# A change to a kernel

A Trainium2 kernel in Tile. Each change is traced through the code before it is run; then its result is given, and at the end why.

## The inputs

From the reference program:

~~~python
D_MODEL = 1024
BATCH = 1
SEQ = 2048
DEPTH = 1
CHUNK = 64
N_LEFT_CHUNKS = 8
HEAD_DIM = 64
D_ATT = 3 * D_MODEL // 8
D_RET = 3 * D_MODEL // 8
D_CONV = D_MODEL - D_ATT - D_RET
D_MIX = D_ATT + D_CONV + D_RET
H_ATT = D_ATT // HEAD_DIM
H_RET = D_RET // HEAD_DIM
CONV_K = 31
REL_CLIP = 128
D_FF = 4 * D_MODEL
D_PLE = 256
ROPE_THETA = 10000.0
EPS = 1e-6
SPLIT_SIZES = [D_ATT, D_ATT, D_ATT, 2 * D_CONV, D_RET, D_RET, D_RET, D_RET]
D_IN = sum(SPLIT_SIZES)
kernel_name = "hymba_style_chunk_causal_hybrid_trunk"
_first_inputs = setup_inputs
_narrow_inputs = setup_inputs
~~~

The reference program's inputs, by name, type and shape:

~~~text
x: float32 [1, 2048, 1024]
p: float32 [1, 1, 2048, 256]
norm_mix_g: float32 [1, 1024]
w_in: float32 [1, 1024, 3200]
qn_g: float32 [1, 64]
kn_g: float32 [1, 64]
rel_bias: float32 [1, 6, 257]
conv_w: float32 [1, 31, 256]
conv_b: float32 [1, 256]
conv_ln_g: float32 [1, 256]
conv_ln_b: float32 [1, 256]
conv_pw_w: float32 [1, 256, 256]
conv_pw_b: float32 [1, 256]
ret_gn_g: float32 [1, 384]
w_o: float32 [1, 1024, 1024]
norm_ffn_g: float32 [1, 1024]
w1: float32 [1, 1024, 4096]
w2: float32 [1, 4096, 1024]
norm_ple_g: float32 [1, 1024]
w_pg: float32 [1, 1024, 1024]
w_ple: float32 [1, 256, 1024]
~~~

## The kernel

This version passes the check below.

~~~python
import math
from contextlib import ExitStack
import numpy as np
import concourse.bass as bass
import concourse.tile as tile
from concourse import mybir
from concourse.masks import make_identity
from concourse._compat import with_exitstack
F32 = mybir.dt.float32
F32R = mybir.dt.float32r
AF = mybir.ActivationFunctionType
ALU = mybir.AluOpType
AX = mybir.AxisListType
P = 128
D = 1024
S = 2048
T = 512
NB = S // T
NT = T // P
KT = D // P
HD = 64
NH = 6
NPAIR = NH // 2
NTAP = 31
DC = 256
DFF = 4096
EPS = 1e-6
UNIT = 1024
HALF = 512
AHEAD = 2500
LATE = -1000
AT, RT = (2, 4, 6), (3, 5, 7)
WOA = [(j, k) for ks in ((0, 1, 2, 3), (4, 5)) for j in range(2) for k in ks] + [(j, k) for j in range(2, KT) for k in range(6)]
@with_exitstack
def trunk(ctx, tc, a, out):
    nc = tc.nc
    V, A, G = nc.vector, nc.scalar, nc.gpsimd
    clk, posn = [0.0], [0.0]
    class PE:
        @staticmethod
        def matmul(o, x, y, start, stop):
            n = y.shape[-1]
            if y.dtype == F32R:
                clk[0] += max(n, 240) / 2200.0 * x.shape[0] / P
            else:
                clk[0] += max(4 * n * x.shape[-1] / P, 240) / 2200.0
            tc.keep_in_program_order(nc.tensor.matmul(o, x, y, start=start, stop=stop))
        @staticmethod
        def transpose(o, x, i):
            clk[0] += 240 / 2200.0
            tc.keep_in_program_order(nc.tensor.transpose(o, x, i))
    cpool = ctx.enter_context(tc.tile_pool(name="const", bufs=1))
    sp = ctx.enter_context(tc.tile_pool(name="sp", bufs=1))
    dram = ctx.enter_context(tc.tile_pool(name="dram", bufs=1, space=bass.MemoryType.DRAM))
    kept, seen = {}, {}
    ps = ctx.enter_context(tc.tile_pool(name="ps", bufs=1, space=bass.MemoryType.PSUM))
    def ctile(name, shape, src=None, dt=F32):
        t = cpool.tile(shape, dt, tag=name, name=name)
        if src is not None:
            nc.sync.dma_start(t, src)
        return t
    def stile(tag, bufs, shape, name=None, dt=F32):
        return sp.tile(list(shape), dt, tag=tag, name=name or tag, bufs=bufs)
    def rawt(name):
        return stile("raw", 2, [P, UNIT], name)
    def big(name, slot):
        return stile(f"big{slot}", 1, [P, 8, T], name, F32R)
    def anat(name):
        return stile("anat", 5, [P, 256], name)
    def rnat(name):
        return stile("rnat", 4, [P, 512], name)
    def etmp(name):
        return stile("et", 4, [P, 256], name)
    def tmp(name, n):
        return stile("t", 4, [P, n], name)
    def kv(name, shape=(P, 512), dt=F32):
        return stile("kv", 17, shape, name, dt)
    def cv(name, dt=F32, n=T):
        return stile("cv", 5, [P, n], name, dt)
    cnt = [0]
    def accb():
        return ps.tile([P, 512], F32, tag="acc", name="acc", bufs=2)
    def sb2(name):
        return ps.tile([P, 1024], F32, tag="s", name=name, bufs=2)
    def wide():
        cnt[0] += 1
        return accb() if cnt[0] % 4 < 2 else sb2("w")[:, :512]
    def rbank(name):
        return ps.tile([P, 512], F32, tag="r", name=name, bufs=1)
    def pob(name):
        return ps.tile([P, T], F32, tag="po", name=name, bufs=1)
    def f(t):
        return t.bitcast(F32)
    def wtile():
        return stile("w", 6, [P, 2, 2, HALF], "w", F32R)
    def wsplit(w, x, n, eng):
        A.activation(w[:, 0, :n], x, AF.Copy)
        eng.tensor_tensor(w[:, 1, :n], x, f(w[:, 0, :n]), ALU.subtract)
    def wstage(key, u, n=HALF):
        d = kept[key] = dram.tile([P, 2, 2, n], F32, tag="k_" + key, name="k_" + key)
        nc.sync.dma_start(d, f(u)[:, :, :, :n])
    def wunit(name, i, n=HALF):
        key = name + "_".join(map(str, i))
        seen[key] = seen.get(key, 0) + 1
        with tc.high_priority(offset=AHEAD):
            u = wtile()
            if key in kept:
                nc.sync.dma_start(f(u)[:, :, :, :n], kept[key])
            else:
                raw = rawt("raw")
                nc.sync.dma_start(raw[:, : 2 * n], a[name][i])
                for c in range(2):
                    wsplit(u[:, c], raw[:, c * n : c * n + n], n, V)
        if key not in kept and seen[key] == (2 if name == "w2" or key in ("wc0", "wc1") else 1):
            wstage(key, u, n)
        return [u[:, 0], u[:, 1]]
    def wnat(name, p, n=HALF):
        ws = [w for i in range(4) for w in wunit(name, (p, i), n)]
        return lambda k: (ws[k][:, 0, :n], ws[k][:, 1, :n])
    def wstat(name, i):
        return blocks(wunit(name, (i,)))
    def blocks(ws):
        return lambda k: tuple(ws[k // 4][:, i, (k % 4) * P : (k % 4) * P + P] for i in range(2))
    def cost(n):
        return 3 * n / 2400.0
    def stream(name, *i):
        got = {}
        def blk(n):
            if n // 8 not in got:
                got.clear()
                got[n // 8] = wunit(name, (*i, n // 8))
            return tuple(got[n // 8][n % 8 // 4][:, s, (n % 4) * P : (n % 4) * P + P] for s in range(2))
        return blk
    def mm3s(o, x, y, start, stop):
        c = cost(o.shape[-1]) / 3
        PE.matmul(o, x[0], y[0], start=start, stop=False)
        yield c
        PE.matmul(o, x[0], y[1], start=False, stop=False)
        yield c
        PE.matmul(o, x[1], y[0], start=False, stop=stop)
    def gemm(items, nk, lag, lhs, rhs, n, evac):
        items = list(items)
        banks = {}
        for step in range((len(items) - 1) * lag + nk):
            for i, it in enumerate(items):
                k = step - i * lag
                if 0 <= k < nk:
                    if k == 0:
                        banks[i] = accb()
                    yield from mm3s(banks[i][:, :n], lhs(it, k), rhs(it, k), k == 0, k == nk - 1)
                    if k == nk - 1:
                        evac(it, banks.pop(i))
                    yield cost(n) / 3
    def tok(xh, xl, k0=0):
        return lambda t, k: (xh[:, k0 + k, t * P : t * P + P], xl[:, k0 + k, t * P : t * P + P])
    def rstd(o, var, n):
        G.tensor_tensor(o, var, nhalf[:, :n], ALU.pow)
    def split_tr(b, hi, lo, scale):
        A.activation(hi, b, AF.Copy, scale=scale)
        V.scalar_tensor_tensor(lo, b, scale, f(hi), ALU.mult, ALU.subtract)
    def stat_steps(w, nk, hi, lo, o, n):
        for k in range(nk):
            yield from mm3s(o, w(k), (hi(k), lo(k)), k == 0, k == nk - 1)
            yield cost(n) / 3
    def low_last(w, nk, hi, lo, o, n):
        c = cost(n) / 3
        for k in range(nk):
            for i in range(2):
                PE.matmul(o, w(k)[i], hi(k), start=(k + i == 0), stop=False)
                yield c
        for k in range(nk):
            PE.matmul(o, w(k)[0], lo(k), start=False, stop=(k == nk - 1))
            yield c
    def sumsq(halves, junk, ss, t):
        for j in range(2):
            A.activation(junk[j], halves[j], AF.Square, scale=1.0 / 32.0, accum_out=ss[:, 2 * t + j : 2 * t + j + 1])
    def meansq(ss, c=0, n=NT):
        v = ss[:, : 2 * NT].rearrange("p (t j) -> p t j", j=2)[:, c : c + n]
        o = ss[:, 2 * NT + c : 2 * NT + c + n]
        V.scalar_tensor_tensor(o, v[:, :, 1], EPS, v[:, :, 0], ALU.add, ALU.add)
        return o
    def rms_split(j, gidx, x, sq):
        h = cur["h"][j]
        g = ng[:, gidx, j : j + 1]
        A.activation(x[0][:, j], h, AF.Copy, scale=g)
        V.scalar_tensor_tensor(x[1][:, j], h, g, f(x[0][:, j]), ALU.mult, ALU.subtract)
        if j == 0:
            A.activation(sq, h, AF.Square)
        else:
            q = tmp("q", T)
            A.activation(q, h, AF.Square)
            V.tensor_tensor(sq, sq, q, ALU.add)
    def rms_rstd(r):
        b = rbank("ms")
        sq = cur["sq"]
        for t in range(NT):
            PE.matmul(b[:, t : t + 1], sq[:, t * P : t * P + P], ones, start=True, stop=True)
        v = stile("rms", 2, [P, 2 * NT])
        V.tensor_scalar(v[:, :NT], b[:, :NT], 1.0 / D, EPS, ALU.mult, ALU.add)
        rstd(v[:, NT:], v[:, :NT], NT)
        yield
        bcast(v[:, NT:], r)
        yield
    def bcast(v, r):
        b = rbank("rb")
        for t in range(NT):
            PE.transpose(b[:, t * P : t * P + P], v[:, t : t + 1].to_broadcast([P, P]), ident)
        A.activation(r, b[:, :T], AF.Copy)
    cur = {}
    W = dict(qk=5.0, st=4.5, ts=2.0, vo=1.6, r0=3.5, r1=2.4, r2=1.8, r3=11, c1=3.5, c2=2.6, c3=0.6)
    def xnorm(blk):
        xh, xl = big("xh", 0), big("xl", 1)
        cur["x"] = xh, xl
        tk = slice(blk * T, blk * T + T)
        ss = stile("xss", 1, [P, 44])
        def stats(t):
            x = [rnat("xs") for _ in range(2)]
            with tc.high_priority(offset=AHEAD):
                for j in range(2):
                    nc.sync.dma_start(x[j], a["x"][blk * T + t * P : blk * T + t * P + P, j * 512 : j * 512 + 512])
            sumsq(x, x, ss, t)
        for k in range(KT):
            raw = rnat("xraw") if blk else kv("xraw")
            with tc.high_priority(offset=AHEAD):
                nc.sync.dma_start(raw, a["xT"][k][:, tk])
            split_tr(raw, xh[:, k], xl[:, k], ng[:, 0, k : k + 1])
            if blk == 0:
                with tc.high_priority(offset=LATE):
                    q = tmp("q", T) if k else kv("sq0")
                    A.activation(q, raw, AF.Square)
                    if k:
                        V.tensor_tensor(sq, sq, q, ALU.add)
                    else:
                        sq = q
            yield
        r = ss[:, 12:16]
        if blk:
            for t in range(NT):
                stats(t)
                yield
            rstd(r, meansq(ss), NT)
        else:
            b = rbank("ms")
            for t in range(NT):
                PE.matmul(b[:, t : t + 1], sq[:, t * P : t * P + P], ones, start=True, stop=True)
            V.tensor_scalar(ss[:, 8:12], b[:, :NT], 1.0 / D, EPS, ALU.mult, ALU.add)
            rstd(r, ss[:, 8:12], NT)
        rk = ss[:, 16:40].rearrange("p (t n) -> p t n", n=NH)
        V.tensor_tensor(rk, kdec.unsqueeze(1).to_broadcast([P, NT, NH]),
                        r.unsqueeze(2).to_broadcast([P, NT, NH]), ALU.mult)
        rh = ss[:, 40:44]
        V.tensor_scalar(rh, r, 0.5, None, ALU.mult)
        cur["r"], cur["rk"], cur["rh"] = r, rk, rh
        yield
    def conv_proj(blk):
        xh, xl = cur["x"]
        hi, lo = (lambda k: xh[:, k]), (lambda k: xl[:, k])
        gls = []
        def sigmoid(b):
            sig = tmp("sig", T)
            V.tensor_tensor(sig, b, cur["R"], ALU.mult)
            A.activation(sig, sig, AF.Tanh, scale=0.5)
            V.scalar_tensor_tensor(sig, sig, 1.0, cur["R"], ALU.add, ALU.mult)
            return sig
        def glu(c, b, sig):
            gl = cv("gl", n=T + NTAP - 1)
            V.tensor_copy(gl[:, : NTAP - 1], hist[:, c])
            V.scalar_tensor_tensor(gl[:, NTAP - 1 :], b, 0.5, sig, ALU.mult, ALU.mult)
            V.tensor_copy(hist[:, c], gl[:, T:])
            gls.append(gl)
        if blk == 0:
            ss = [sb2("cvp") for _ in range(2)]
            bs = [s[:, i * 512 : i * 512 + 512] for s in ss for i in range(2)]
            for i in range(4):
                yield from stat_steps(cur["w"][i], KT, hi, lo, bs[i], T)
        else:
            for c in range(2):
                if c == 0:
                    cur["R"] = cv("R")
                    bcast(cur["r"], cur["R"])
                b = accb()
                yield from stat_steps(wstat("wc", 2 * c), KT, hi, lo, b, T)
                sig = sigmoid(b)
                b = accb()
                yield from stat_steps(wstat("wc", 2 * c + 1), KT, hi, lo, b, T)
                glu(c, b, sig)
        def rest():
            if blk == 0:
                cur["R"] = cv("R")
                bcast(cur["r"], cur["R"])
                yield
                for c in range(2):
                    glu(c, bs[2 * c + 1], sigmoid(bs[2 * c]))
            ys = []
            with tc.high_priority(offset=LATE):
                for c in range(2):
                    gl = gls[c]
                    y = cv("y")
                    V.tensor_scalar(y, gl[:, :T], cw[:, c, 0:1], cvec[:, 0, c : c + 1], ALU.mult, ALU.add)
                    for j in range(1, NTAP):
                        V.scalar_tensor_tensor(y, gl[:, j : j + T], cw[:, c, j : j + 1], y, ALU.mult, ALU.add)
                    ys.append(y)
            cur["ys"] = ys
            yield
        if blk:
            for _ in rest():
                pass
        else:
            cur["rest"] = rest
    def pw_tile():
        pww = stile("rat", 1, [P, 2, 2 * DC], "pww", F32R)
        if "pw" in kept:
            nc.sync.dma_start(f(pww), kept["pw"])
        else:
            raw = tmp("pwraw", 512)
            nc.sync.dma_start(raw, a["pw"])
            A.activation(pww[:, 0], raw, AF.Copy)
            V.tensor_tensor(pww[:, 1], raw, f(pww[:, 0]), ALU.subtract)
            kept["pw"] = dram.tile([P, 2, 2 * DC], F32, tag="k_pw", name="k_pw")
            nc.sync.dma_start(kept["pw"], f(pww))
        return pww
    def consts():
        for t, n in ((gng, "ret_gn_g"), (rmask, "rmask"), (geps, "geps"), (gstate, "gstate")):
            nc.sync.dma_start(t, a[n])
        yield
    def conv_mix():
        ys, pww = cur["ys"], pw_tile()
        mh, ml = mix()
        z = [cv("z") for _ in range(2)]
        for u in range(2):
            b = rbank("cvt")
            b2 = b.rearrange("p (t n) -> p t n", n=DC)
            s6 = stile("s6", 2, [P, 20])
            for i in range(2):
                t = 2 * u + i
                for c in range(2):
                    PE.transpose(b2[:, i, c * P : c * P + P], ys[c][:, t * P : t * P + P], ident)
            for i in range(2):
                V.bn_stats(s6[:, 6 * i : 6 * i + 6], b2[:, i])
                V.bn_aggr(s6[:, 12 + 2 * i : 14 + 2 * i], s6[:, 6 * i : 6 * i + 6])
            mv = s6[:, 12:16].rearrange("p (t c) -> p t c", c=2)
            V.tensor_scalar(s6[:, 16:18], mv[:, :, 1], EPS, None, ALU.add)
            rstd(s6[:, 18:20], s6[:, 16:18], 2)
            for i in range(2):
                V.tensor_scalar(z[u][:, i * DC : i * DC + DC], b2[:, i], s6[:, 12 + 2 * i : 13 + 2 * i],
                                s6[:, 18 + i : 19 + i], ALU.subtract, ALU.mult)
            yield W["c1"]
        hl = []
        for c in range(2):
            b = rbank("cvb")
            for t in range(NT):
                PE.transpose(b[:, t * P : t * P + P], z[t // 2][:, (t % 2) * DC + c * P : (t % 2) * DC + c * P + P], ident)
            u = tmp("u", T)
            A.activation(ys[c], b, AF.Tanh, bias=cvh[:, 1, c : c + 1], scale=cvh[:, 0, c : c + 1])
            A.activation(u, b, AF.Identity, bias=cvh[:, 1, c : c + 1], scale=cvh[:, 0, c : c + 1])
            V.scalar_tensor_tensor(ys[c], ys[c], 1.0, u, ALU.add, ALU.mult)
            yh, yl = cv("yh", F32R), cv("yl", F32R)
            A.activation(yh, ys[c], AF.Copy)
            V.tensor_tensor(yl, ys[c], f(yh), ALU.subtract)
            hl.append((yh, yl))
            yield W["c2"]
        yield W["c3"]
        for c in range(2):
            b = rbank("cpw")
            w = lambda k: tuple(pww[:, i, k * DC + c * P : k * DC + c * P + P] for i in range(2))
            for k in range(2):
                for _ in mm3s(b, w(k), hl[k], k == 0, k == 1):
                    yield 0
                yield 0
            bias = cvec[:, 3, c : c + 1]
            A.activation(mh[:, c], b, AF.Identity, bias=bias)
            V.scalar_tensor_tensor(ml[:, c], b, bias, f(mh[:, c]), ALU.add, ALU.subtract)
            yield W["c2"]
    def att_proj(p):
        xh, xl = cur["x"]
        r = cur["r"]
        nats = [None] * NT
        v = kv("v", (P, NT, P))
        cur["an", p], cur["v", p] = nats, v
        def evac(t, b):
            n = anat("an")
            raw, sq = etmp("qk"), etmp("sq")
            rt = r[:, t : t + 1]
            A.activation(raw, b[:, :256], AF.Copy, scale=rt)
            A.activation(v[:, t], b[:, 256:384], AF.Copy, scale=rt)
            A.activation(sq, raw, AF.Square)
            ss = stile("ass", 4, [P, 12])
            V.tensor_reduce(ss[:, 0:4], sq.rearrange("p (g d) -> p g d", d=HD), AX.X, ALU.add)
            V.tensor_scalar(ss[:, 4:8], ss[:, 0:4], 1.0 / HD, EPS, ALU.mult, ALU.add)
            rstd(ss[:, 8:12], ss[:, 4:8], 4)
            V.tensor_tensor(n.rearrange("p (g d) -> p g d", d=HD), raw.rearrange("p (g d) -> p g d", d=HD),
                            ss[:, 8:12].unsqueeze(2).to_broadcast([P, 4, HD]), ALU.mult)
            nats[t] = n
        rhs = wnat("wa", p, 384)
        yield from gemm(range(NT), KT, 5, tok(xh, xl), lambda t, k: rhs(k), 384, evac)
    def mix():
        if "m" not in cur:
            cur["m"] = big("mh", 2), big("ml", 3)
        return cur["m"]
    def att_mix(p):
        nats, v = cur["an", p], cur["v", p]
        kprev, vprev = kvc[p]
        hs = slice(0, HD), slice(HD, P)
        q = [kv("q", dt=F32R) for _ in range(2)]
        k = [kv("k", dt=F32R) for _ in range(2)]
        b = sb2("qkT")
        for j in range(2):
            for t in range(NT):
                PE.transpose(b[:, j * T + t * P : j * T + t * P + P], nats[t][:, j * P : j * P + P], ident)
        for j, (x, gain) in enumerate(((q, qg), (k, kg))):
            split_tr(b[:, j * T : j * T + T], x[0], x[1], gain[:, 0:1])
        yield W["qk"]
        rs = stile("rs", 2, [P, 16])
        bias = []
        for h in range(2):
            bt = stile("bias", 2, [P, 640])
            with tc.high_priority(offset=200):
                nc.sync.dma_start(bt, a["bias"][2 * p + h])
            bias.append(bt)
        po = pob("po")
        def scores(t):
            x = slice(t * P, t * P + P)
            ss = [sb2("sc") for _ in range(2)]
            c0 = t * P if kprev is not None else 512
            c1 = 512 + (t + 1) * P
            segs = [(k, 0, 512, c1 - 512)]
            if kprev is not None:
                segs.append((kprev, c0, c0, 512 - c0))
            for kk, ko, so, n in segs:
                for i, (a_, b_) in enumerate(((0, 0), (0, 1), (1, 0))):
                    for h in range(2):
                        PE.matmul(ss[h][:, so : so + n], q[a_][hs[h], x], kk[b_][hs[h], ko : ko + n],
                                  start=(i == 0), stop=(i == 2))
            n = c1 - c0
            out = []
            for h, s in enumerate(ss):
                pt = tmp("pt", 640)
                nm = stile("nm", 3, [P, 1])
                V.tensor_tensor_reduce(pt[:, :n], s[:, c0:c1], bias[h][:, 640 - n :], -1.0, 3e38,
                                       ALU.add, ALU.min, nm[:, 0:1])
                A.activation(pt[:, :n], pt[:, :n], AF.Exp, bias=nm[:, 0:1], scale=-1.0,
                             accum_out=rs[:, 2 * t + h : 2 * t + h + 1])
                out.append((s, pt, c0 // P, n // P))
            return out
        def trans(t, h, s, pt, g0, nch):
            n = nch * P
            for c in range(nch):
                PE.transpose(s[:, c * P : c * P + P], pt[:, c * P : c * P + P], ident)
            pT = tmp("pT", 640)
            if h == 0:
                A.activation(pT[:, :n], s[:, :n], AF.Copy)
            else:
                V.tensor_copy(pT[:, :n], s[:, :n])
            return pT
        def values(t, pT, g0, nch):
            for c in range(nch):
                g = g0 + c
                vv = vprev[:, g] if g < 4 else v[:, g - 4]
                for h in range(2):
                    hr = slice(h * HD, h * HD + HD)
                    PE.matmul(po[hr, t * P : t * P + P], vv[:, hr], pT[h][:, c * P : c * P + P],
                              start=(c == 0), stop=(c == nch - 1))
        sc = []
        def both(t):
            sc[:] = scores(t)
            return clk[0] + W["st"]
        rdy = both(0)
        pT = span = None
        for t in range(NT):
            yield rdy - clk[0]
            if t:
                values(t - 1, pT, *span)
            pT = [trans(t, h, *sc[h]) for h in range(2)]
            span = sc[0][2:]
            yield W["ts"]
            if t < NT - 1:
                rdy = both(t + 1)
        V.reciprocal(rs[:, 8:16], rs[:, 0:8])
        rb = tmp("rb", T).rearrange("p (t n) -> p t n", n=P)
        V.tensor_copy(rb.rearrange("p t (h d) -> p (t h) d", d=HD),
                      rs[:, 8:16].unsqueeze(2).to_broadcast([P, 8, HD]))
        yield W["vo"]
        b = sb2("rT")
        for i in range(NT):
            PE.transpose(b[:, i * P : i * P + P], rb[:, i], ident)
        rT = tmp("rT", T)
        A.activation(rT, b[:, :T], AF.Copy)
        values(NT - 1, pT, *span)
        yield 0
        kvc[p] = k, v
        mh, ml = mix()
        V.tensor_tensor(rT, po, rT, ALU.mult)
        A.activation(mh[:, AT[p]], rT, AF.Copy)
        V.tensor_tensor(ml[:, AT[p]], rT, f(mh[:, AT[p]]), ALU.subtract)
        yield 0
    def ret_proj(blk, p):
        xh, xl = cur["x"]
        r, rk = cur["r"], cur["rk"]
        if p == 0:
            cs = cur["cs"] = stile("cs", 1, [P, NT, 96])
            with tc.high_priority(offset=200):
                nc.sync.dma_start(cs, a["rope"][blk])
        cs = cur["cs"]
        nats = [None] * NT
        cur["rn", p] = nats
        def evac(t, b):
            n = rnat("rn")
            raw, rb = etmp("rqk"), etmp("rb")
            rt = r[:, t : t + 1]
            A.activation(raw, b[:, :256], AF.Copy, scale=rt)
            for h in range(2):
                x = slice(256 + h * HD, 256 + h * HD + HD)
                A.activation(n[:, x], b[:, x], AF.Copy, scale=rk[:, t, 2 * p + h : 2 * p + h + 1])
            A.activation(n[:, 384:], b[:, 384:], AF.Copy, scale=cur["rh"][:, t : t + 1])
            bc = lambda x, m: x.unsqueeze(1).to_broadcast([P, m, 32])
            r4 = raw.rearrange("p (g s d) -> p g s d", s=2, d=32)
            b4 = rb.rearrange("p (g s d) -> p g s d", s=2, d=32)
            V.tensor_tensor(b4[:, :, 0], r4[:, :, 1], bc(cs[:, t, 32:64], 4), ALU.mult)
            V.tensor_tensor(b4[:, :, 1], r4[:, :, 0], bc(cs[:, t, 64:], 4), ALU.mult)
            V.tensor_tensor(n[:, :256].rearrange("p (g d) -> p g d", d=32), raw.rearrange("p (g d) -> p g d", d=32),
                            bc(cs[:, t, :32], 8), ALU.mult)
            V.tensor_tensor(n[:, :256], n[:, :256], rb, ALU.add)
            e = etmp("e")[:, :P]
            A.activation(e, n[:, 384:], AF.Tanh)
            V.scalar_tensor_tensor(n[:, 384:], e, 1.0, n[:, 384:], ALU.add, ALU.mult)
            nats[t] = n
        rhs = wnat("wr", p)
        yield from gemm(range(NT), KT, 5, tok(xh, xl), lambda t, k: rhs(k), 512, evac)
    def ret_mix(p):
        ns = cur["rn", p]
        hrs = slice(0, HD), slice(HD, P)
        now, nxt = st[p]
        st[p].reverse()
        b = rbank("rkv")
        for t in range(NT):
            PE.matmul(b[:, t * P : t * P + P], ns[t][:, P : 2 * P], ns[t][:, 256:384], start=True, stop=True)
        states = [now] + stm + [nxt]
        for t in range(NT):
            for hr in hrs:
                V.scalar_tensor_tensor(states[t + 1][hr, hr], states[t][hr, hr], gstate[hr, p : p + 1],
                                       b[hr, t * P + hr.start : t * P + hr.stop], ALU.mult, ALU.add)
        yield W["r0"]
        b = rbank("rqT")
        for t in range(NT):
            PE.transpose(b[:, t * P : t * P + P], ns[t][:, :P], ident)
        qT = stile("rq", 1, [P, T])
        for h, hr in enumerate(hrs):
            V.tensor_copy(qz[hr, :, h], b[hr].rearrange("p (t n) -> p t n", n=P))
        A.activation(qT, b, AF.Copy)
        yield W["r1"]
        b = rbank("rkT")
        for t in range(NT):
            PE.transpose(b[:, t * P : t * P + P], ns[t][:, P : 2 * P], ident)
        kT = stile("rk", 1, [P, T])
        A.activation(kT, b, AF.Copy)
        yield W["r1"]
        at = stile("rat", 1, [P, NT, 2 * P])
        mask = rmask[:, 2 * p : 2 * p + 2].rearrange("p h n -> p (h n)").unsqueeze(1).to_broadcast([P, 2, 2 * P])
        for u in range(2):
            b = rbank("rsc")
            for i in range(2):
                t = 2 * u + i
                PE.matmul(b[:, i * 256 : i * 256 + 256], kT[:, t * P : t * P + P],
                          qz[:, t].rearrange("p h n -> p (h n)"), start=True, stop=True)
            V.tensor_tensor(at[:, 2 * u : 2 * u + 2], b.rearrange("p (t n) -> p t n", n=256), mask, ALU.mult)
            yield W["r2"]
        b = rbank("rout")
        for t in range(NT):
            PE.matmul(b[:, t * P : t * P + P], qT[:, t * P : t * P + P], states[t], start=True, stop=False)
            for h in range(2):
                PE.matmul(b[:, t * P + h * HD : t * P + h * HD + HD], at[:, t, h * P : h * P + P],
                          ns[t][:, 256 + h * HD : 256 + h * HD + HD], start=False, stop=(h == 1))
        o = stile("ro", 1, [P, T])
        A.activation(o, b, AF.Copy)
        g6 = stile("g6", 1, [P, 80])
        mv = g6[:, 48:64].rearrange("p (g c) -> p g c", c=2)
        for g in range(8):
            V.bn_stats(g6[:, 6 * g : 6 * g + 6], o[:, g * HD : g * HD + HD])
            V.bn_aggr(g6[:, 48 + 2 * g : 50 + 2 * g], g6[:, 6 * g : 6 * g + 6])
        V.tensor_tensor(g6[:, 64:72].rearrange("p (t h) -> p t h", h=2), mv[:, :, 1].rearrange("p (t h) -> p t h", h=2),
                        geps[:, 2 * p : 2 * p + 2].unsqueeze(1).to_broadcast([P, NT, 2]), ALU.add)
        rstd(g6[:, 72:80], g6[:, 64:72], 8)
        o3 = o.rearrange("p (g d) -> p g d", d=HD)
        V.tensor_tensor(o3, o3, mv[:, :, 0].unsqueeze(2).to_broadcast([P, 8, HD]), ALU.subtract)
        V.tensor_tensor(o3, o3, g6[:, 72:80].unsqueeze(2).to_broadcast([P, 8, HD]), ALU.mult)
        for t in range(NT):
            x = slice(t * P, t * P + P)
            V.tensor_tensor(o[:, x], o[:, x], ns[t][:, 384:], ALU.mult)
        yield W["r3"]
        mh, ml = mix()
        b = rbank("roT")
        for t in range(NT):
            PE.transpose(b[:, t * P : t * P + P], o[:, t * P : t * P + P], ident)
        split_tr(b, mh[:, RT[p]], ml[:, RT[p]], gng[:, p : p + 1])
        yield 0
    def wo_a(blk):
        mh, ml = mix()
        tk = slice(blk * T, blk * T + T)
        h = cur["h"] = [kv("h") for _ in range(KT)]
        with tc.high_priority(offset=AHEAD):
            for j in range(KT):
                nc.sync.dma_start(h[j], a["xT"][j][:, tk])
        w = stream("w_oa")
        banks = {}
        for i, (j, k) in enumerate(WOA):
            if k == 0:
                banks[j] = accb()
            yield from mm3s(banks[j], w(i), (mh[:, k], ml[:, k]), k == 0, k == 5)
            if k == 5:
                with tc.high_priority(offset=60):
                    V.tensor_tensor(h[j], h[j], banks.pop(j), ALU.add)
            yield cost(T) / 3
    def wo_b():
        mh, ml = mix()
        h = cur["h"]
        x = cur["x2"] = big("xh", 0), big("xl", 1)
        sq = cur["sq"] = rnat("sq")
        cur["r2"] = None
        w = stream("w_ob")
        for j in range(KT):
            b = wide()
            for k in range(2):
                yield from mm3s(b, w(2 * j + k), (mh[:, 6 + k], ml[:, 6 + k]), k == 0, k == 1)
                if k == 1:
                    with tc.high_priority(offset=60):
                        V.tensor_tensor(h[j], h[j], b, ALU.add)
                    rms_split(j, 1, x, sq)
                yield cost(T) / 3
        del cur["m"]
    def norm2():
        r = cv("r2")
        for _ in rms_rstd(r):
            yield
        cur["r2"] = r
    def ffn1(g):
        hid = cur["hid", g] = big("hid", 2 + g % 2)
        xh, xl = cur["x2"]
        held = []
        def evac(j, b):
            r = tmp("r", T)
            s = tmp("s", T)
            V.scalar_tensor_tensor(r, b, 0.0, cur["r2"], ALU.max, ALU.mult)
            A.activation(hid[:, j], r, AF.Square)
            A.activation(s, r, AF.Square)
            V.tensor_tensor(hid[:, 4 + j], s, f(hid[:, j]), ALU.subtract)
        for j in range(4):
            b = wide()
            steps = (low_last if g == j == 0 else stat_steps)(wstat("w1", 4 * g + j), KT, lambda k: xh[:, k], lambda k: xl[:, k], b, T)
            for c in steps:
                while held and cur["r2"] is not None:
                    evac(*held.pop(0))
                yield c
            held.append((j, b))
        while held:
            evac(*held.pop(0))
    def ffn2(g, last):
        h, hid = cur["h"], cur["hid", g]
        if last:
            x = cur["x3"] = big("xh", 0), big("xl", 1)
            sq = cur["sq"] = cv("sq")
        w = stream("w2", g)
        for j in range(KT):
            b = wide()
            for k in range(4):
                yield from mm3s(b, w(4 * j + k), (hid[:, k], hid[:, 4 + k]), k == 0, k == 3)
                if k == 3:
                    V.tensor_tensor(h[j], h[j], b, ALU.add)
                    if last:
                        rms_split(j, 2, x, sq)
                yield cost(T) / 3
    def late():
        x = cur["x3"] = big("xh", 2), big("xl", 3)
        sq = cur["sq"] = rnat("sq")
        for j in range(KT):
            rms_split(j, 2, x, sq)
            yield
    def late_rstd():
        cur["r3"] = stile("ro", 1, [P, T], "r3")
        yield from rms_rstd(cur["r3"])
    def ple_load(blk):
        pt = cur["pt"] = []
        with tc.high_priority(offset=AHEAD):
            for k in range(2):
                raw = tmp("praw", T)
                nc.sync.dma_start(raw, a["pT"][k][:, blk * T : blk * T + T])
                ph, pl = f(rnat("ph")).bitcast(F32R), f(rnat("pl")).bitcast(F32R)
                A.activation(ph, raw, AF.Copy)
                V.tensor_tensor(pl, raw, f(ph), ALU.subtract)
                pt.append((ph, pl))
        yield
    def gate(blk, half):
        xh, xl = cur["x3"]
        h = cur["h"]
        tk = slice(blk * T, blk * T + T)
        pt = cur["pt"]
        w = stream("w_g", half)
        held = []
        for i in range(4):
            j = 4 * half + i
            end = blk == NB - 1 and j == KT - 1
            ws = [w(10 * i + k) for k in range(10)]
            for x in (slice(0, T // 2), slice(T // 2, T)) if end else (slice(0, T),):
                n = x.stop - x.start
                gt = tmp("gate", T)[:, :n]
                o = None
                for k in (*range(2), *range(2, 10)) if j == 0 else (*range(2, 10), *range(2)):
                    if k == 0:
                        o = e = sb2("ple")[:, :n]
                    elif k == 2:
                        o = b = accb()[:, :n]
                    y = pt[k] if k < 2 else (xh[:, k - 2], xl[:, k - 2])
                    yield from mm3s(o, ws[k], (y[0][:, x], y[1][:, x]), k in (0, 2), k in (1, 9))
                    if k == 9:
                        V.tensor_tensor(gt, b, cur["r3"][:, x], ALU.mult)
                        A.activation(gt, gt, AF.Tanh, scale=0.5)
                    if k == (9 if j == 0 else 1):
                        V.scalar_tensor_tensor(gt, gt, 1.0, e, ALU.add, ALU.mult)
                        V.scalar_tensor_tensor(h[j][:, x], gt, 0.5, h[j][:, x], ALU.mult, ALU.add)
                        held.append((out[j * P : j * P + P, blk * T + x.start : blk * T + x.stop], h[j][:, x]))
                    if held and (end or k == 6):
                        nc.sync.dma_start(*held.pop())
                    yield cost(n) / 3
        while held:
            nc.sync.dma_start(*held.pop())
    kvc = [(None, None)] * NPAIR
    ng_ = DFF // 512
    segs, start = [], {}
    total = [0.0]
    def seg(name, gen, c):
        start[name] = (total[0], c)
        segs.append(gen)
        total[0] += c
    cP, cA = 32 * cost(512), 32 * cost(384)
    for b in range(NB):
        seg(("conv", b), lambda b=b: conv_proj(b), cP)
        if b:
            for half in range(2):
                seg(("gate", b - 1, half), lambda b=b, half=half: gate(b - 1, half), cP + 8 * cost(512))
        for p in range(NPAIR):
            seg(("ap", b, p), lambda p=p: att_proj(p), cA)
            seg(("rp", b, p), lambda b=b, p=p: ret_proj(b, p), cP)
        seg(("woa", b), lambda b=b: wo_a(b), 48 * cost(512))
        seg(("wob", b), wo_b, 16 * cost(512))
        seg(("g1", b, 0), lambda: ffn1(0), cP)
        for g in range(ng_):
            if g + 1 < ng_:
                seg(("g1", b, g + 1), lambda g=g: ffn1(g + 1), cP)
            seg(("g2", b, g), lambda b=b, g=g: ffn2(g, g == ng_ - 1 and b == NB - 1), cP)
    for half in range(2):
        seg(("gate", NB - 1, half), lambda half=half: gate(NB - 1, half), cP + 8 * cost(512))
    tasks = []
    AS, RS, RT0, CS, CE, RE, LE, LF, NE, NF, GE, GF, AS0, CS0, CE0 = 0.4, 0.35, 0.09, 0.4, 0.5, 0.95, 0.4, 0.7, 0.4, 0.55, 0.16, 0.22, 0.4, 0.5, 0.5
    def at(name, frac):
        s, c = start[name]
        return s + frac * c
    def spread(n, t0, t1):
        return [t0 + (t1 - t0) * i / (n - 1) for i in range(n)]
    def place(gen, ts):
        tasks.append([ts, gen, None])
    chains = [[], []]
    def chain(i, gen, start, end):
        chains[i].append([start, end, gen, None, 0.0])
    L = NB - 1
    place(lambda: first, [at(("conv", 0), 0.9)])
    place(lambda: cur["rest"](), [at(("ap", 0, 0), 0.03), at(("ap", 0, 0), 0.07)])
    place(consts, [at(("rp", 0, 0), 0.3)])
    for b in range(NB):
        if b:
            place(lambda b=b: xnorm(b), spread(13, at(("g2", b - 1, 6), 0.05), at(("g2", b - 1, 7), 0.95)))
            place(late, spread(8, at(("conv", b), 0.01), at(("conv", b), LE)))
            place(lambda b=b: ple_load(b - 1), [at(("conv", b), 0.3)])
            place(late_rstd, [at(("conv", b), LF), at(("conv", b), LF + 0.28)])
        for p in range(NPAIR):
            nxt = ("rp", b, p + 1) if p < 2 else ("wob", b)
            chain(0, lambda p=p: att_mix(p), at(("rp", b, p), AS if b or p else AS0), at(nxt, AS if p < 2 else 0.0))
            chain(1, lambda p=p: ret_mix(p), at(("ap", b, p + 1), RS) if p < 2 else at(("woa", b), RT0),
                  at(nxt, RE if p < 2 else 0.0))
            if p == 0:
                chain(1, conv_mix, at(("ap", b, 1), CS0), at(("rp", b, 2), CE0))
        place(norm2, [at(("g1", b, 0), NE), at(("g1", b, 0), NF)])
    place(lambda: ple_load(L), [at(("g2", L, 7), 0.0)])
    place(late_rstd, [at(("gate", L, 0), GE), at(("gate", L, 0), GF)])
    def advance(pos):
        posn[0] = pos
        for t in list(tasks):
            while t[0] and t[0][0] <= pos:
                t[0].pop(0)
                if t[2] is None:
                    t[2] = t[1]()
                next(t[2], None)
            if not t[0]:
                for _ in t[2]:
                    pass
                tasks.remove(t)
        for c in chains:
            while c and c[0][0] <= pos:
                t = c[0]
                if t[1] > pos and clk[0] < t[4]:
                    break
                if t[3] is None:
                    t[3] = t[2]()
                try:
                    d = next(t[3])
                    t[4] = clk[0] + d + 0.01
                except StopIteration:
                    c.pop(0)
    with tc.high_priority(offset=AHEAD):
        nhalf = ctile("nhalf", [P, 8])
        G.memset(nhalf, -0.5)
        ng = ctile("ng", [P, 3, KT])
        ident = ctile("ident", [P, P])
        make_identity(nc, ident)
        ones = ctile("ones", [P, 1])
        A.activation(ones, nhalf[:, 0:1], AF.Copy, scale=-2.0)
        kdec = ctile("kdec", [P, NH], a["kdec"])
    first = xnorm(0)
    raw = rawt("raw")
    u = wtile()
    with tc.high_priority(offset=3 * AHEAD):
        nc.sync.dma_start(ng, a["norm_g"])
    for c in range(2):
        with tc.high_priority(offset=AHEAD):
            next(first)
        x = slice(c * HALF, c * HALF + HALF)
        with tc.high_priority(offset=2 * AHEAD):
            nc.sync.dma_start(raw[:, x], a["wc"][0][:, x])
        with tc.high_priority(offset=AHEAD):
            wsplit(u[:, c], raw[:, x], HALF, V)
    seen["wc0"] = 1
    cur["w"] = [blocks([u[:, 0], u[:, 1]])]
    for k in range(2, KT):
        next(first)
        if k == 3:
            cur["w"].append(wstat("wc", 1))
    cur["w"] += [wstat("wc", i) for i in (2, 3)]
    qg = ctile("qg", [P, 1], a["qn_g"])
    V.tensor_scalar(qg, qg, HD ** -0.5, None, ALU.mult)
    kg = ctile("kg", [P, 1], a["kn_g"])
    cw = ctile("cw", [P, 2, NTAP], a["conv_w"])
    cvec = ctile("cvec", [P, 4, 2], a["cvec"])
    cvh = ctile("cvh", [P, 2, 2])
    V.tensor_scalar(cvh, cvec[:, 1:3], 0.5, None, ALU.mult)
    gng = ctile("gng", [P, NPAIR])
    rmask = ctile("rmask", [P, NH, P])
    geps = ctile("geps", [P, NH])
    gstate = ctile("gstate", [P, NPAIR])
    hist = ctile("hist", [P, 2, NTAP - 1])
    G.memset(hist, 0.0)
    qz = ctile("qz", [P, NT, 2, P])
    G.memset(qz, 0.0)
    st = []
    for p in range(NPAIR):
        st.append([ctile(f"st{p}{i}", [P, P]) for i in range(2)])
        for x in st[p]:
            G.memset(x, 0.0)
    stm = [ctile(f"stm{i}", [P, P]) for i in range(NT - 1)]
    for x in stm:
        G.memset(x, 0.0)
    pos = 0.0
    for gen in segs:
        for c in gen():
            pos += c
            advance(pos)
    advance(1e9)
def _consts():
    pos = np.arange(S, dtype=np.float32)
    inv = np.float32(10000.0) ** (-np.arange(0, HD, 2, dtype=np.float32) / np.float32(HD))
    ang = pos[:, None] * inv[None, :]
    cs = np.concatenate([np.cos(ang), -np.sin(ang), np.sin(ang)], axis=1).astype(np.float32)
    rope = cs.reshape(NB, NT, P, 96).transpose(0, 2, 1, 3)
    g = 1.0 - 2.0 ** (-5.0 - np.arange(NH, dtype=np.float64))
    lg = np.log(g)
    n = np.arange(P)
    k_, q_ = n[:, None], n[None, :]
    same = (k_ // 64) == (q_ // 64)
    dist = np.where(same, np.abs(q_ - k_), q_ - k_)
    keep = same | (q_ > k_)
    ex = dist - (q_ + 1) - (127 - k_)
    mask = np.where(keep[:, None, :], np.exp(lg[None, :, None] * ex[:, None, :]), 0.0)
    qd = np.exp(lg[None, :] * (n[:, None] + 1)) / 8.0
    kd = np.exp(lg[None, :] * (127 - n[:, None]))
    gst = np.repeat(np.exp(lg * P).reshape(NPAIR, 2).T, HD, axis=0)
    c = lambda x: np.ascontiguousarray(x, dtype=np.float32)
    return dict(rope=c(rope), rmask=c(mask), kdec=c(kd), geps=c(EPS / (qd * qd)), gstate=c(gst))
def _layout(i):
    c = np.ascontiguousarray
    o = {}
    o["x"] = i["x"][0]
    o["pT"] = c(i["p"][0, 0].T).reshape(2, P, S)
    o["xT"] = c(i["x"][0].T).reshape(KT, P, S)
    o["norm_g"] = c(np.stack([i["norm_mix_g"][0], i["norm_ffn_g"][0], i["norm_ple_g"][0]]).reshape(3, KT, P).transpose(2, 0, 1))
    win = i["w_in"][0]
    def units(cols, nu):
        n = cols.shape[1]
        nk = cols.shape[0] // (nu * P)
        return cols.reshape(nu, nk, P, n).transpose(0, 2, 1, 3).reshape(nu, P, nk * n)
    def pair(offs, p):
        return np.concatenate([win[:, f + p * P : f + p * P + P] for f in offs], axis=1)
    o["wa"] = c(np.stack([units(pair((0, 384, 768), p), 4) for p in range(NPAIR)]))
    o["wr"] = c(np.stack([units(pair((1664, 2048, 2432, 2816), p), 4) for p in range(NPAIR)]))
    o["wc"] = c(np.concatenate([units(win[:, f : f + P], 1) for f in (1408, 1152, 1536, 1280)]))
    o["pw"] = c(units(i["conv_pw_w"][0], 1)[0])
    wo = i["w_o"][0].reshape(8, P, D)[[3, 4, 0, 5, 1, 6, 2, 7]].reshape(D, D)
    def blocks(w, order):
        b = [w[k * P : k * P + P, j * P : j * P + P] for j, k in order]
        return np.concatenate(b, axis=1).reshape(P, -1, 8 * P).transpose(1, 0, 2)
    o["w_oa"] = c(blocks(wo, WOA))
    o["w_ob"] = c(blocks(wo, [(j, k) for j in range(KT) for k in (6, 7)]))
    w1 = i["w1"][0]
    o["w1"] = c(np.concatenate([units(w1[:, f : f + P], 1) for f in range(0, DFF, P)]))
    w2 = i["w2"][0]
    o["w2"] = c(np.stack([blocks(w2, [(j, 4 * g + k) for j in range(KT) for k in range(4)]) for g in range(8)]))
    wg = np.concatenate([i["w_ple"][0], i["w_pg"][0]], axis=0)
    o["w_g"] = c(np.stack([blocks(wg, [(4 * f + j, k) for j in range(4) for k in range(10)]) for f in range(2)]))
    q = np.arange(P)[:, None]
    j = np.arange(640)[None, :]
    rel = np.clip(512 + q - j, -128, 128) + 128
    dead = ((q < 64) & (j >= 576)) | ((q >= 64) & (j < 64))
    o["bias"] = c(np.where(dead[None], np.float32(-1e30), i["rel_bias"][0][:, rel]))
    o["qn_g"] = c(np.tile(i["qn_g"][0], 2)[:, None])
    o["kn_g"] = c(np.tile(i["kn_g"][0], 2)[:, None])
    o["conv_w"] = c(i["conv_w"][0].T.reshape(2, P, NTAP).transpose(1, 0, 2))
    o["cvec"] = c(np.stack([i[k][0].reshape(2, P) for k in ("conv_b", "conv_ln_g", "conv_ln_b", "conv_pw_b")]).transpose(2, 0, 1))
    o["ret_gn_g"] = c(i["ret_gn_g"][0].reshape(NPAIR, P).T)
    o.update(_consts())
    return o
def kernel(**inputs):
    import concourse.bacc as _bacc
    from concourse.bass_utils import run_bass_kernel_spmd as _run
    nc = _bacc.Bacc("TRN2", target_bir_lowering=False, num_devices=1, dynamic_dma_scratch_size=1024)
    arrays, aps = {}, {}
    for name, arr in _layout({k: np.asarray(v) for k, v in inputs.items()}).items():
        arr = np.ascontiguousarray(arr)
        arrays[f"in_{name}_dram"] = arr
        aps[name] = nc.dram_tensor(f"in_{name}_dram", arr.shape, mybir.dt.from_np(arr.dtype), kind="ExternalInput").ap()
    o = nc.dram_tensor("out_0_dram", (D, S), F32, kind="ExternalOutput").ap()
    with tile.TileContext(nc) as tc:
        trunk(tc, aps, o)
    r = _run(nc, [arrays], core_ids=[0])
    return np.ascontiguousarray(r.results[0]["out_0_dram"].T).reshape(1, S, D)
~~~

## The check

Each version is built for the chip and then run in the instruction-level simulator with its race detector on. The run must end, and the outputs must be finite and agree with the reference within bounds. A version can fail by a data race, a semaphore race, a deadlock, NaN or inf, wrong values, a read of memory that it has not written, or a refusal by the build. The simulator fills memory that was never written with NaN and refuses most reads of bytes that still belong to an earlier tile. Tile gives a tile its slot at its first write; tiles of one tag take their slots in the order in which the code first writes them, while other ready work may be reordered; a deadlock over slots is found when the kernel is built.

## Change 1, to the kernel above

~~~diff
--- before.py
+++ after.py
@@ -207,7 +207,7 @@
             PE.transpose(b[:, t * P : t * P + P], v[:, t : t + 1].to_broadcast([P, P]), ident)
         A.activation(r, b[:, :T], AF.Copy)
     cur = {}
-    W = dict(qk=5.0, st=4.5, ts=2.0, vo=1.6, r0=3.5, r1=2.4, r2=1.8, r3=11, c1=3.5, c2=2.6, c3=0.6)
+    W = dict(qk=5.0, st=4.5, ts=2.0, vo=1.6, r0=3.5, r1=2.4, r2=1.8, r3=11, c1=5.0, c2=4.0, c3=0.6)
     def xnorm(blk):
         xh, xl = big("xh", 0), big("xl", 1)
         cur["x"] = xh, xl
@@ -307,24 +307,19 @@
                 pass
         else:
             cur["rest"] = rest
-    def pw_tile():
-        pww = stile("rat", 1, [P, 2, 2 * DC], "pww", F32R)
-        if "pw" in kept:
-            nc.sync.dma_start(f(pww), kept["pw"])
-        else:
-            raw = tmp("pwraw", 512)
-            nc.sync.dma_start(raw, a["pw"])
-            A.activation(pww[:, 0], raw, AF.Copy)
-            V.tensor_tensor(pww[:, 1], raw, f(pww[:, 0]), ALU.subtract)
-            kept["pw"] = dram.tile([P, 2, 2 * DC], F32, tag="k_pw", name="k_pw")
-            nc.sync.dma_start(kept["pw"], f(pww))
-        return pww
+    def load_pw():
+        cur["pw"] = pww = ctile("pww", [P, 2, 2 * DC], dt=F32R)
+        raw = tmp("pwraw", 512)
+        nc.sync.dma_start(raw, a["pw"])
+        A.activation(pww[:, 0], raw, AF.Copy)
+        V.tensor_tensor(pww[:, 1], raw, f(pww[:, 0]), ALU.subtract)
+        yield
     def consts():
-        for t, n in ((gng, "ret_gn_g"), (rmask, "rmask"), (geps, "geps"), (gstate, "gstate")):
+        for t, n in ((gng, "ret_gn_g"), (geps, "geps"), (gstate, "gstate")):
             nc.sync.dma_start(t, a[n])
         yield
     def conv_mix():
-        ys, pww = cur["ys"], pw_tile()
+        ys, pww = cur["ys"], cur["pw"]
         mh, ml = mix()
         z = [cv("z") for _ in range(2)]
         for u in range(2):
@@ -530,6 +525,8 @@
         ns = cur["rn", p]
         hrs = slice(0, HD), slice(HD, P)
         now, nxt = st[p]
+        rm = stile("rm", 1, [P, 2, P])
+        nc.sync.dma_start(rm, a["rmask"][:, 2 * p : 2 * p + 2])
         st[p].reverse()
         b = rbank("rkv")
         for t in range(NT):
@@ -551,11 +548,11 @@
         b = rbank("rkT")
         for t in range(NT):
             PE.transpose(b[:, t * P : t * P + P], ns[t][:, P : 2 * P], ident)
-        kT = stile("rk", 1, [P, T])
+        kT = stile("ro", 1, [P, T], "rk")
         A.activation(kT, b, AF.Copy)
         yield W["r1"]
         at = stile("rat", 1, [P, NT, 2 * P])
-        mask = rmask[:, 2 * p : 2 * p + 2].rearrange("p h n -> p (h n)").unsqueeze(1).to_broadcast([P, 2, 2 * P])
+        mask = rm.rearrange("p h n -> p (h n)").unsqueeze(1).to_broadcast([P, 2, 2 * P])
         for u in range(2):
             b = rbank("rsc")
             for i in range(2):
@@ -757,10 +754,12 @@
         return [t0 + (t1 - t0) * i / (n - 1) for i in range(n)]
     def place(gen, ts):
         tasks.append([ts, gen, None])
-    chains = [[], []]
+    chains = [[], [], []]
+    rfree = [0.0]
     def chain(i, gen, start, end):
         chains[i].append([start, end, gen, None, 0.0])
     L = NB - 1
+    place(load_pw, [at(("ap", 0, 0), 0.5)])
     place(lambda: first, [at(("conv", 0), 0.9)])
     place(lambda: cur["rest"](), [at(("ap", 0, 0), 0.03), at(("ap", 0, 0), 0.07)])
     place(consts, [at(("rp", 0, 0), 0.3)])
@@ -770,13 +769,15 @@
             place(late, spread(8, at(("conv", b), 0.01), at(("conv", b), LE)))
             place(lambda b=b: ple_load(b - 1), [at(("conv", b), 0.3)])
             place(late_rstd, [at(("conv", b), LF), at(("conv", b), LF + 0.28)])
+        if b:
+            chain(2, conv_mix, at(("ap", b, 1), 0.6), at(("rp", b, 2), 0.9))
+        else:
+            chain(2, conv_mix, at(("ap", b, 2), 0.1), at(("rp", b, 2), 0.9))
         for p in range(NPAIR):
             nxt = ("rp", b, p + 1) if p < 2 else ("wob", b)
             chain(0, lambda p=p: att_mix(p), at(("rp", b, p), AS if b or p else AS0), at(nxt, AS if p < 2 else 0.0))
             chain(1, lambda p=p: ret_mix(p), at(("ap", b, p + 1), RS) if p < 2 else at(("woa", b), RT0),
                   at(nxt, RE if p < 2 else 0.0))
-            if p == 0:
-                chain(1, conv_mix, at(("ap", b, 1), CS0), at(("rp", b, 2), CE0))
         place(norm2, [at(("g1", b, 0), NE), at(("g1", b, 0), NF)])
     place(lambda: ple_load(L), [at(("g2", L, 7), 0.0)])
     place(late_rstd, [at(("gate", L, 0), GE), at(("gate", L, 0), GF)])
@@ -795,13 +796,15 @@
         for c in chains:
             while c and c[0][0] <= pos:
                 t = c[0]
-                if t[1] > pos and clk[0] < t[4]:
+                if t[1] > pos and clk[0] < (t[4] if c is chains[0] else max(t[4], rfree[0])):
                     break
                 if t[3] is None:
                     t[3] = t[2]()
                 try:
                     d = next(t[3])
                     t[4] = clk[0] + d + 0.01
+                    if c is not chains[0]:
+                        rfree[0] = clk[0] + 2.0
                 except StopIteration:
                     c.pop(0)
     with tc.high_priority(offset=AHEAD):
@@ -841,7 +844,6 @@
     cvh = ctile("cvh", [P, 2, 2])
     V.tensor_scalar(cvh, cvec[:, 1:3], 0.5, None, ALU.mult)
     gng = ctile("gng", [P, NPAIR])
-    rmask = ctile("rmask", [P, NH, P])
     geps = ctile("geps", [P, NH])
     gstate = ctile("gstate", [P, NPAIR])
     hist = ctile("hist", [P, 2, NTAP - 1])
~~~

### Trace

**Step 1. The hunks.**
- `W`: `c1` 3.5→5.0, `c2` 2.6→4.0. These are pacing delays in `clk` units.
- `pw_tile` goes and `load_pw` comes: `pww` moves from tag `rat` to a const tile, held in `cur["pw"]`.
- `consts` no longer loads `rmask`.
- `conv_mix` takes `cur["pw"]`.
- `ret_mix` loads `rm` (tag `rm`, 1 buffer, [P,2,P]) by DMA.
- `kT` moves from tag `rk` to tag `ro` (1 buffer).
- `mask` is built from `rm`.
- There are three chains instead of two, plus a shared `rfree`.
- `load_pw` is placed at ("ap",0,0)+0.5.
- `conv_mix` moves from chain 1 to chain 2 with new start and end points.
- `advance` uses `max(t[4], rfree[0])` for chains 1 and 2, and sets `rfree[0] = clk[0] + 2.0` after a step.
- The `rmask` const tile goes.

**Step 2. `pww`.** Who writes it before the first read? `load_pw` runs at half of segment ap(0,0). It DMAs `raw`, then writes `pww[:, 0]` by activation and `pww[:, 1]` by subtract. The first `conv_mix` starts at ap(0,2)+0.1, so `cur["pw"]` exists by then. The matmuls slice `pww[:, i, k*DC + c*P : ...]`; the largest end is 256+128+128 = 512 = 2·DC. Both halves are F32R written by engines, as in the other weight splits. Tag `t` slots are sized for 640 columns, so 512 fits.

**Step 3. `rm` and the mask.** `a["rmask"]` is [P,6,P], and the slice 2p:2p+2 gives [P,2,P], the shape of `rm`. The rearrange yields [P,256], broadcast to [P,2,256], matching `at[:, 2u:2u+2]`. `rm` has one slot, and all `ret_mix` calls are in chain 1 and finish in turn. The two mask multiplies for p come before the DMA for p+1. No name `rmask` is left in `consts` or at the const tiles.

**Step 4. Tag `ro`, one buffer.** `kT` is last read by the `rsc` matmuls at u=1. `o = stile("ro", ...)` is first written after the `rout` matmuls, which come later. The other user is `r3`, written in conv(b) and last read in gate(b-1,1), before ap(b,0). `ret_mix(0)` of block b starts at ap(b,1)+0.35. The last block's `r3` comes after all mixes. No lifetimes cross.

**Step 5. Space.** Const: `rmask` −3072 bytes, `pww` +4096. In `sp`: `rk` −2048, `rm` +1024. The net is 0 bytes. Tag `rat` still holds `at` at 4096 bytes.

**Step 6. The PSUM bank of tag `r`.** `rbank` has `bufs=1`, and both `ret_mix` and `conv_mix` take it. Which tiles stay open across a yield? In `ret_mix` every bank is written and read between two yields: `rkv`, `rqT`, `rkT`, `rsc`, `rout`, `roT`. In `conv_mix`, `cvt` and `cvb` are too. The `cpw` tile is not:

`b = rbank("cpw")` ... `for _ in mm3s(b, ...): yield 0` / `yield 0`, then the activation and the V op.

There are six matmuls with a yield after each, and the evacuation is in the seventh step. Before the change, both generators were in chain 1, where a generator must end before the next begins. Now they are in separate chains.

**Step 7. Does `rfree` keep chain 1 out while `cpw` is open?** After each chain 2 step, `rfree = clk + 2.0`. Chain 2's own next step also waits for it. When `clk` reaches `rfree`, `for c in chains` visits chain 1 before chain 2. So a `ret_mix` step that is due goes first, with `cpw` half accumulated. `rfree` is a spacing, not a lock; it also stretches `cpw` to more than 12 `clk` units per c.

**Step 8. Block 0 by hand, `clk` 0 at the start of ap(0,2).** A transpose costs 0.11, an F32R matmul of 512 columns 0.23.
- conv step 1 (u=0) at about 2, next due 7.4; step 2 at 7.4, ends 7.8, next due 12.8.
- `ret_mix(1)` starts at ap(0,2)+0.35, near 8 to 10. Its step 1 (rkv) ends near 10.7, next due 14.2.
- conv c=0 at 12.8; ret rqT at 15.2; conv c=1 at 17.7; ret rkT at 20.1; conv's empty `c3` step at 22.6.
- At 24.6 chain 1 is first: rsc u=0. rsc u=1 follows at 27.5, then rout at 30.4, ending 32.3, with the next step due at 43.3 (`r3=11`).
- conv's first `cpw` matmul is at 34.3. Six more steps at least 2.2 apart put the evacuation near 47.8.
- `ret_mix` step 7 falls due at 43.3, while `cpw` lacks its last matmuls.

Do the deadlines intervene? rp(0,2)+0.9 lies past 16.8+20 of stream work plus side work, above 50, so nothing is forced before that.

**Step 9. Is the hit an accident of the estimate?** If `cpw` begins after rout, it needs over 13 units against a gap of 11. If it begins earlier, the rsc and rout steps, only about 2 to 3 apart, fall inside. The c=1 pass opens another such window. Only a `cpw` phase starting after roT escapes, and A at 34 is well before 43. In later blocks conv starts at ap(b,1)+0.6, and its c=1 window, roughly 65 to 79, holds the start of `ret_mix(1)` at ap(b,2)+0.35, near 70. That gives a second place.

**Step 10. What follows from the interleaving?** `ret_mix` takes `rbank("roT")` and issues transposes; `PE.transpose` wraps `tc.keep_in_program_order`. Their first write needs the only `r` slot. That slot is held by `cpw` until its activation and `scalar_tensor_tensor` have read it. Those readers need the remaining `cpw` matmuls, which come later in the pinned PE order, behind the roT transposes. The transposes wait for the slot, and the slot waits for matmuls behind the transposes. Reordering on V or A cannot break this cycle.

**Step 11. Remaining places.** `load_pw` is a single-step task, and its trailing yield is drained by `for _ in t[2]`. Tag `cv` has 5 buffers; `yl` of c=0 waits for a `z` slot, freed by the c=1 transposes, which do not depend on `yl`, so it closes. `mix()` is safe in either order because it creates the pair once.

**Step 12. Weighing.** Operands, shapes, space and first writes hold up. The one fault is the single `r` bank held open across yields while the other chain may take it under a fixed TensorE order. The forecast is a slot deadlock found at build time, before any value is computed. The doubt left is in the clock estimates, though several windows would all have to be missed.

Verdict before the run: it deadlocks (chance of passing: 7 in 100).

### Result

The version deadlocked.

~~~text
DeadlockException: Deadlock detected!
Tile cs_5997 (needed by I-5998, InstDMACopy from kernel.py::497) is waiting for a slot of tag 'cs' (without tag= or offset=, a tile's tag is its name) of pool 'sp' (bufs=1); all of that tag's slots are held by cs_586.
Tile bias_6117 (needed by I-6118, InstDMACopy from kernel.py::413) is waiting for a slot of tag 'bias' (without tag= or offset=, a tile's tag is its name) of pool 'sp' (bufs=2); all of that tag's slots are held by bias_2023, bias_2025.
Tile w_2353 (needed by I-2356, InstActivation from kernel.py::97) is waiting for a slot of tag 'w' (without tag= or offset=, a tile's tag is its name) of pool 'sp' (bufs=6); all of that tag's slots are held by w_1827, w_1836, w_1845, w_1854, w_2169, w_2244.
Tile raw_2487 (needed by I-2488, InstDMACopy from kernel.py::111) is waiting for a slot of tag 'raw' (without tag= or offset=, a tile's tag is its name) of pool 'sp' (bufs=2); all of that tag's slots are held by raw_2354, raw_2452.
Tile rm_6346 (needed by I-6347, InstDMACopy from kernel.py::529) is waiting for a slot of tag 'rm' (without tag= or offset=, a tile's tag is its name) of pool 'sp' (bufs=1); all of that tag's slots are held by rm_2218.
Tile roT_2044 (needed by I-2045, InstMatmult from kernel.py::51) is waiting for a slot of tag 'r' of pool 'ps' (bufs=1); all of that tag's slots are held by cpw_1939.
Tile h_2158 (needed by I-2166, InstDMACopy from kernel.py::599) is waiting for a slot of tag 'kv' of pool 'sp' (bufs=17); all of that tag's slots are held by h_2152, h_2153, h_2154, h_2155, h_2156, h_2157, k_1295, k_1296, k_1970, k_1971, k_684, k_685, q_1968, q_1969, v_1462, v_313, v_844.
If the tiles on a line above must be live at the same time, raise bufs= for their tag or give some of them another tag.
  line 939, in kernel: with tile.TileContext(nc) as tc:
~~~

## Trying a fix

Steps 6 and 10 found this fault: `roT_2044` waits for tag 'r' (bufs=1), held by `cpw_1939`. The other lines are tiles queued behind. A repair must let no `r` bank stay open across a yield; only `cpw` does, so its matmuls and evacuation become one step.

~~~diff
--- before.py
+++ after.py
@@ -361,6 +361,5 @@
             for k in range(2):
                 for _ in mm3s(b, w(k), hl[k], k == 0, k == 1):
-                    yield 0
-                yield 0
+                    pass
             bias = cvec[:, 3, c : c + 1]
             A.activation(mh[:, c], b, AF.Identity, bias=bias)
~~~

All six `cpw` matmuls and both readers are now issued before `ret_mix` can take `r`, so no pinned transpose stands ahead of a matmul that frees the bank. The three chains, `rfree`, `pww` and `rm` stay, and no space changes. The remaining risk is tag `t`: `u` could wait for attention tiles while an `r` step comes first. By the estimated windows, `conv_mix` passes its `u` steps outside that span, so a pass is likely. Chance of passing: 82 in 100.

The patched version passed the check.

The run confirms that the patched version passes; it was not run on a chip. The patch cures the fault and keeps the three chains and `rfree`, giving up the spreading of the `cpw` matmuls between other steps. "A repair must let no `r` bank stay open across a yield" is too strong: in `advance`, keeping the other chain out until the evacuation would also do. The forecast's risk over tag `t` did not show.

## Why change 1 failed

The rule that decides the case: with one slot in a tag and a pinned TensorE order, while a tile holds the slot, no TensorE write that opens another tile of that tag may stand ahead of a matmul that the slot's release still needs. It comes from `bufs=1` and `tc.keep_in_program_order`. Before the change the same yields were harmless, because `conv_mix` and `ret_mix` shared chain 1, where one had to end before the next began.

On a chip. The build stops while the instructions are being ordered, so no program exists and nothing reaches a chip.

The trace in hindsight. The forecast was right, and by the right cause. Step 6 found the bank left open across yields, step 7 saw that `rfree` is no lock, and step 10 closed the cycle. Recounted: 512/2200 = 0.23 plus 2.0 gives about 2.23 per step, so six steps take over 13 against `r3=11`.

Steps 8 and 9 rest partly on estimated side work ("above 50", "roughly 65 to 79"), which the output does not confirm. In step 9, "Only a `cpw` phase starting after roT escapes" leaves out a phase that ends before `ret_mix` takes its first `r` bank. The result settles step 12's doubt whether some window is hit. The second place named in step 9 was not tested apart from the first; the patched version lacks it too, since `cpw` no longer yields before its evacuation.

To carry over. When interleaved generators are split into separate chains, list each tile of a shared single-slot tag that stays open across a yield, and check whether another generator can, while that tile is open, put the first write of another tile of that tag into the pinned TensorE order ahead of a matmul that the open tile's release still needs. A time spacing between steps does not exclude this.
